# A change to a kernel

A Trainium2 kernel in Tile. Each change is traced through the code before it is run; then its result is given, and at the end why.

## The inputs

From the reference program:

~~~python
D_MODEL = 1024
BATCH = 1
SEQ = 512
DEPTH = 2
GRID_W = 64
NA_HEADS = 8
NA_HEAD_DIM = 64
NA_WIDTH = NA_HEADS * NA_HEAD_DIM
NA_WIN_R = 8
NA_WIN_C = 16
DA_HEADS = 4
DA_HEAD_DIM = 64
DA_V_DIM = 2 * DA_HEAD_DIM
DA_WIDTH = DA_HEADS * DA_V_DIM
MIX_WIDTH = NA_WIDTH + DA_WIDTH
IN_COLS = 4 * NA_WIDTH + 4 * DA_WIDTH
Q_BLOCK = 128
T5_BUCKETS = 32
T5_MAX_EXACT = 8
T5_MAX_DIST = 128
NORM_EPS = 1e-6
SUBLN_EPS = 1e-5
kernel_name = "hybrid_natten_diffattn_encoder"
_drawn_inputs = setup_inputs
def setup_inputs(seed: int = 0) -> dict:
    key = jax.random.key(seed)
    ks = jax.random.split(key, 12)
    f32 = jnp.float32
    x = jax.random.normal(ks[0], (BATCH, SEQ, D_MODEL), f32)
    norm_g = 1.0 + 0.01 * jax.random.normal(ks[1], (DEPTH, D_MODEL), f32)
    w_in = jax.random.normal(ks[2], (DEPTH, D_MODEL, IN_COLS), f32) * D_MODEL ** -0.5
    na_rpb = 0.1 * jax.random.normal(ks[3], (DEPTH, NA_HEADS, 2 * NA_WIN_R - 1, 2 * NA_WIN_C - 1), f32)
    lambda_q1 = 0.1 * jax.random.normal(ks[4], (DEPTH, DA_HEAD_DIM), f32)
    lambda_k1 = 0.1 * jax.random.normal(ks[5], (DEPTH, DA_HEAD_DIM), f32)
    lambda_q2 = 0.1 * jax.random.normal(ks[6], (DEPTH, DA_HEAD_DIM), f32)
    lambda_k2 = 0.1 * jax.random.normal(ks[7], (DEPTH, DA_HEAD_DIM), f32)
    subln_g = 1.0 + 0.01 * jax.random.normal(ks[8], (DEPTH, DA_V_DIM), f32)
    t5_table = 0.1 * jax.random.normal(ks[9], (T5_BUCKETS, DA_HEADS), f32)
    w_out = jax.random.normal(ks[10], (DEPTH, MIX_WIDTH, D_MODEL), f32) * MIX_WIDTH ** -0.5
    final_g = 1.0 + 0.01 * jax.random.normal(ks[11], (D_MODEL,), f32)
    return {"x": x, "norm_g": norm_g, "w_in": w_in, "na_rpb": na_rpb,
            "lambda_q1": lambda_q1, "lambda_k1": lambda_k1,
            "lambda_q2": lambda_q2, "lambda_k2": lambda_k2,
            "subln_g": subln_g, "t5_table": t5_table,
            "w_out": w_out, "final_g": final_g}
def setup_inputs(seed=0):
    import zlib
    import numpy as np
    out = dict(_drawn_inputs(seed))
    spreads = {}
    factors = {'norm_g': 5.848, 'na_rpb': 7.171, 'lambda_q1': 2.965, 'subln_g': 8.0, 'final_g': 5.654}
    for name, (base, spread) in spreads.items():
        noise = np.random.default_rng([zlib.crc32(name.encode()), seed]).standard_normal(out[name].shape)
        drawn = base * np.exp(spread * noise) if base else spread * noise
        out[name] = __import__('jax').numpy.asarray(drawn.astype(out[name].dtype))
    for name, factor in factors.items():
        out[name] = (out[name] * factor).astype(out[name].dtype)
    return out
~~~

## The kernel

This version passes the check below.

~~~python
import math
from contextlib import ExitStack
import concourse.bass as bass
import concourse.tile as tile
from concourse import mybir
from concourse.masks import make_identity
from concourse._compat import with_exitstack
F32 = mybir.dt.float32
F32R = mybir.dt.float32r
AF = mybir.ActivationFunctionType
ALU = mybir.AluOpType
PSUM = bass.MemoryType.PSUM
DRAM = bass.MemoryType.DRAM
P = 128
S = 512
D = 1024
DEPTH = 2
KC = D // P
ROWS = 8
GW = 64
NB = 4
C8 = 8
HW = S + 64
NEG_BIG = 1e30
W4_BUFS = 6
WARM = (7, 2)
WRAW_BUFS = 2
QK_BUFS = 4
ORDER = ("VB0", "QB0", "QB1", "VB1", "QB2", "GB0", "QB3", "VA0", "QA0", "GB1",
         "QA1", "VA1", "QA2", "QA3", "GA0", "GA1")
FILL_B = 5400
FILL_A = 7200
A_TILES = ((0, 1), (1, 1), (2, 1), (0, 3))
A_PV = ((1, 128, 128, 0, 128), (3, 640, 256, 256, 128), (0, 0, 768, 0, 384), (2, 384, 128, 128, 128))
NA_BLOCKS = ((0, (0, 1, 2, 3)), (1, (0, 1, 2, 3)), (3, (2, 3, 0, 1)))
UNITS = tuple(u + str(i) for u in ("VB", "VA", "QB", "QA", "GB", "GA") for i in range(4 if u[0] == "Q" else 2))
T5_EDGES = (1, 2, 3, 4, 5, 6, 7, 8, 12, 16, 23, 32, 46, 64, 91, 512)
def _view(t, off, dims):
    return bass.AP(tensor=t.tensor, offset=t.offset + off, ap=[list(t.ap[0])] + [list(d) for d in dims])
@with_exitstack
def hybrid_encoder(ctx: ExitStack, tc: tile.TileContext, x, norm_g, w_in, na_rpb,
                   lambda_q1, lambda_k1, lambda_q2, lambda_k2,
                   subln_g, t5_table, w_out, final_g, out):
    nc = tc.nc
    const = ctx.enter_context(tc.tile_pool(name="const", bufs=1))
    big = ctx.enter_context(tc.tile_pool(name="big", bufs=2))
    wp = ctx.enter_context(tc.tile_pool(name="wp", bufs=2))
    qk = ctx.enter_context(tc.tile_pool(name="qk", bufs=2))
    w4 = ctx.enter_context(tc.tile_pool(name="w4", bufs=W4_BUFS))
    ypool = ctx.enter_context(tc.tile_pool(name="ypool", bufs=4))
    work = ctx.enter_context(tc.tile_pool(name="work", bufs=2))
    small = ctx.enter_context(tc.tile_pool(name="small", bufs=6))
    dram = ctx.enter_context(tc.tile_pool(name="dram", bufs=1, space=DRAM))
    ps_p = ctx.enter_context(tc.tile_pool(name="ps_p", bufs=3, space=PSUM))
    ps_s = ctx.enter_context(tc.tile_pool(name="ps_s", bufs=2, space=PSUM))
    ps_t = ctx.enter_context(tc.tile_pool(name="ps_t", bufs=2, space=PSUM))
    ps_v = ctx.enter_context(tc.tile_pool(name="ps_v", bufs=1, space=PSUM))
    V, A, G, T = nc.vector, nc.scalar, nc.gpsimd, nc.tensor
    g_first = w4.tile([1, D], F32, name="g_row", tag="w4k")
    A.dma_start(out=g_first, in_=norm_g[0:1, :])
    ident = const.tile([P, P], F32, name="ident")
    make_identity(nc, ident)
    nhalf = const.tile([P, NB], F32, name="nhalf")
    G.memset(nhalf, -0.5)
    ones_r = const.tile([P, 2], F32R, name="ones_r")
    A.activation(out=ones_r, in_=nhalf[:, 0:2], func=AF.Copy, scale=-2.0)
    one_row = const.tile([1, P], F32, name="one_row")
    V.memset(one_row, 1.0)
    def load_raw(src, hf):
        r = wp.tile([P, 4, 256], F32, name="wraw", bufs=WRAW_BUFS)
        nc.sync.dma_start(out=r.rearrange("p k c -> p (k c)"), in_=src[hf])
        return r
    soon = []
    class Weights:
        def __init__(self, seq):
            self.seq = seq
            self.raw = {}
            self.work = []
            self.ready = {}
            self.taken = 0
        def load(self, n, hf):
            if n < len(self.seq):
                self.raw[n, hf] = load_raw(self.seq[n][0], hf)
        def queue(self, n):
            if n >= len(self.seq):
                return
            if self.seq[n][1]:
                wh, wl = (qk.tile([P, 4, S], F32R, name="kt", bufs=2).rearrange("p k (a c) -> p (k a) c", a=2)
                          for _ in range(2))
            else:
                wh = wp.tile([P, KC, 256], F32R, name="wh")
                wl = wp.tile([P, KC, 256], F32R, name="wl")
            self.ready[n] = (wh, wl)
            def hi(i):
                r = self.raw[n, i // 2]
                A.copy(out=wh[:, 2 * i:2 * i + 2, :], in_=r[:, 2 * (i % 2):2 * (i % 2) + 2, :])
            def lo(i):
                r = self.raw[n, i // 2]
                ks = slice(2 * i, 2 * i + 2)
                V.tensor_tensor(out=wl[:, ks, :], in0=r[:, 2 * (i % 2):2 * (i % 2) + 2, :],
                                in1=wh[:, ks, :].bitcast(F32), op=ALU.subtract)
                if i % 2:
                    self.load(n + 1, i // 2)
            for i in range(5):
                self.work.append((n, [lambda i=i: lo(i - 1)] * (i > 0) + [lambda i=i: hi(i)] * (i < 4)))
        def piece(self):
            while soon:
                soon.pop(0)()
            if self.work:
                for f in self.work.pop(0)[1]:
                    f()
        def take(self, ahead=1):
            n = self.taken
            self.taken += 1
            while self.work and self.work[0][0] <= n:
                self.piece()
            for i in range(ahead):
                self.queue(max(self.ready) + 1)
            return self.ready.pop(n) if len(self.ready) > 1 else self.ready[n]
    def bias_b(h):
        y = work.tile([P, 560], F32, name="yb")
        nc.sync.dma_start(out=y, in_=t5_table[h])
        return y
    def bias_a(l, h):
        ba = work.tile([P, 12 * 64], F32, name="ba")
        nc.sync.dma_start(out=ba, in_=na_rpb[l, h])
        return ba
    def lambda_load(l):
        lv = work.tile([P, 4, 64], F32, name="lv", tag="s2", bufs=3)
        for i, t in enumerate((lambda_q1, lambda_k1, lambda_q2, lambda_k2)):
            nc.gpsimd.dma_start(out=lv[:, i, :], in_=t[l:l + 1, :].broadcast_to([P, 64]))
        sg = const.tile([P, 1], F32, name=f"sg{l}")
        nc.gpsimd.dma_start(out=sg, in_=subln_g[l:l + 1, :].rearrange("o d -> d o"))
        return lv, sg
    def lambdas(l, lv, sg):
        pr = work.tile([P, 2, 64], F32, name="pr", tag="s2", bufs=3)
        V.tensor_tensor(out=pr, in0=lv[:, 0::2, :], in1=lv[:, 1::2, :], op=ALU.mult)
        sm = small.tile([P, 2], F32, name="sm", bufs=1)
        V.tensor_reduce(out=sm, in_=pr, axis=mybir.AxisListType.X, op=ALU.add)
        A.activation(out=sm, in_=sm, func=AF.Exp)
        lam_init = 0.8 - 0.6 * math.exp(-0.3 * l)
        nlam = const.tile([P, 1], F32, name=f"nlam{l}")
        V.tensor_tensor(out=nlam, in0=sm[:, 1:2], in1=sm[:, 0:1], op=ALU.subtract)
        V.tensor_scalar_add(nlam, nlam, -lam_init)
        V.tensor_scalar_mul(sg, sg, 0.5 * (1.0 - lam_init))
        return nlam, sg
    def split(ps, oh, ol):
        A.copy(out=oh, in_=ps)
        V.tensor_tensor(out=ol, in0=ps, in1=oh.bitcast(F32), op=ALU.subtract)
    def rstd(ss):
        rs = small.tile([P, 1], F32, name="rs")
        G.tensor_tensor(out=rs, in0=ss, in1=nhalf[:, 0:1], op=ALU.pow)
        return rs
    def norm_stat(xt):
        junk = w4.tile([P, D], F32, name="w4k")
        ss = small.tile([P, 1], F32, name="ss")
        A.activation(out=junk, in_=xt, func=AF.Square, scale=1.0 / 32, accum_out=ss)
        G.tensor_scalar_add(ss, ss, 1e-6)
        return junk, rstd(ss)
    def spread(row):
        gps = [ps_s.tile([P, S], F32, name="st") for _ in range(2)]
        for i, gp in enumerate(gps):
            T.matmul(out=gp, lhsT=one_row, rhs=row[:, i * S:(i + 1) * S], start=True, stop=True)
        return gps
    def norm_scale(xt, gps, xn, rs):
        for hf in range(2):
            cs = slice(hf * S, (hf + 1) * S)
            V.scalar_tensor_tensor(out=xn[:, cs], in0=xt[:, cs], scalar=rs, in1=gps[hf],
                                   op0=ALU.mult, op1=ALU.mult)
    def norm_turn(t, xn):
        c0 = 64 + t * P
        for hf in range(2):
            pt = ps_t.tile([P, 4, P], F32, name="pt")
            for i in range(4):
                kc = 4 * hf + i
                T.transpose(out=pt[:, i, :], in_=xn[:, kc * P:(kc + 1) * P], identity=ident)
            ks = slice(4 * hf, 4 * hf + 4)
            split(pt, hTh[:, ks, c0:c0 + P], hTl[:, ks, c0:c0 + P])
        if t == NB - 1:
            for z in (hTh, hTl):
                nc.sync.dma_start(out=z[:, :, 0:64].bitcast(F32), in_=z[:, :, S:HW].bitcast(F32))
    def norm_apply(t, xt, gps, xn, rs):
        norm_scale(xt, gps, xn, rs)
        norm_turn(t, xn)
    def proj_fm(w, col, c0, done):
        wh, wl = w
        pp = ps_p.tile([P, S], F32, name="pp")
        cs = slice(col, col + P)
        n = 0
        for a, b in ((wh, hTh), (wh, hTl), (wl, hTh)):
            for kc in range(KC):
                T.matmul(out=pp, lhsT=a[:, kc, cs], rhs=b[:, kc, c0:c0 + S],
                         start=(n == 0), stop=(n == 3 * KC - 1))
                n += 1
                if n == 3 * KC:
                    done(pp)
                yield 230
    def proj_tm(w, c0, done):
        wh, wl = w
        pp = ps_p.tile([P, S], F32, name="pp")
        n = 0
        for kc in range(KC):
            for a, b in ((kh, wh), (kh, wl), (kl, wh)):
                T.matmul(out=pp[:, 0:256], lhsT=a[kc][:, c0:c0 + P], rhs=b[:, kc, :],
                         start=(n == 0), stop=(n == 3 * KC - 1))
                n += 1
                if n == 3 * KC:
                    done(pp)
                yield 118
    def evac_q(pp):
        res = []
        for m in range(2):
            q = qk.tile([P, S], F32R, name="qs", bufs=QK_BUFS)
            src = pp[64 * m:64 * m + 64, :]
            A.activation(out=q[0:64], in_=src, func=AF.Copy, scale=0.125)
            V.scalar_tensor_tensor(out=q[64:128], in0=src, scalar=0.125, in1=q[0:64].bitcast(F32),
                                   op0=ALU.mult, op1=ALU.subtract)
            res.append(q)
        return res
    def evac_k(pp, natural, direct=False):
        kt = qk.tile([P, 4, S], F32R, name="kt", bufs=2)
        for m in range(2):
            src = pp[64 * m:64 * m + 64, :]
            if natural:
                src = src.rearrange("p (b r c) -> p b r c", r=ROWS, c=C8)
            for p0 in (0, 64) if direct else (0,):
                kh, kl = kt[p0:p0 + 64, m, :], kt[p0:p0 + 64, 2 + m, :]
                if natural:
                    kh, kl = (z.rearrange("p (r b c) -> p b r c", r=ROWS, c=C8) for z in (kh, kl))
                A.copy(out=kh, in_=src)
                V.tensor_tensor(out=kl, in0=src, in1=kh.bitcast(F32), op=ALU.subtract)
        if not direct:
            soon.append(lambda: A.dma_start(out=kt[64:128].bitcast(F32), in_=kt[0:64].bitcast(F32)))
        return [(kt[:, m, :], kt[:, 2 + m, :]) for m in range(2)]
    def evac_gate(pp):
        th = work.tile([P, S], F32, name="th", bufs=2)
        A.activation(out=th, in_=pp, func=AF.Tanh, scale=0.5)
        u = work.tile([P, S], F32, name="u", bufs=2)
        V.scalar_tensor_tensor(out=u, in0=th, scalar=1.0, in1=pp, op0=ALU.add, op1=ALU.mult)
        return u
    late, later, turns = [], [], []
    def run(jobs):
        while jobs:
            jobs.pop(0)()
    def attn_b(h, q, k, vt, yb, nlam, sg, yout, fill, finished):
        pair = {}
        def weigh(qp):
            if qp == 0:
                pair["pv"] = ps_v.tile([P, S], F32, name="pv")
            pv, (ph, pl) = pair["pv"], pair[qp]
            n = 0
            for kt in range(4):
                for vs, pp in ((0, ph), (0, pl), (1, ph)):
                    T.matmul(out=pv[:, qp * 256:(qp + 1) * 256], lhsT=vt[:, kt, h % 2, vs, :], rhs=pp[:, kt, :],
                             start=(n == 0), stop=(n == 11))
                    n += 1
            if qp == 1:
                close(pv)
        def close(pv):
            sq, su = (work.tile([64, S], F32, name=nm, tag="s2", bufs=3) for nm in ("sq", "su"))
            A.activation(out=sq, in_=pv[0:64], func=AF.Square)
            A.activation(out=su, in_=pv[64:P], func=AF.Square)
            V.tensor_tensor(out=sq, in0=sq, in1=su, op=ALU.add)
            A.activation(out=yout, in_=pv, func=AF.Copy, scale=sg)
            sr = work.tile([P, S], F32R, name="sr", tag="s2", bufs=3)
            A.copy(out=sr[0:64], in_=sq)
            V.tensor_tensor(out=sr[64:P], in0=sq, in1=sr[0:64].bitcast(F32), op=ALU.subtract)
            later.append(lambda: head_norm(pv, sr))
        def head_norm(pv, sr):
            T.matmul(out=pv[0:2, :], lhsT=ones_r, rhs=sr, start=True, stop=True)
            row = work.tile([1, S], F32, name="row", tag="th", bufs=2)
            V.tensor_scalar(out=row, in0=pv[0:1, :], scalar1=1.0 / P, scalar2=1e-5, op0=ALU.mult, op1=ALU.add)
            ms = small.tile([P, 4], F32, name="ms")
            nc.gpsimd.dma_start(out=ms, in_=row.rearrange("o (p a) -> o p a", a=4))
            rs = small.tile([P, 4], F32, name="rsb")
            G.tensor_tensor(out=rs, in0=ms, in1=nhalf, op=ALU.pow)
            rs_d = dram.tile([1, S], F32, name="rs_d", bufs=2)
            nc.gpsimd.dma_start(out=rs_d.rearrange("o (p a) -> (o p) a", a=4), in_=rs)
            rb = work.tile([P, S], F32, name="rb", tag="u", bufs=2)
            nc.gpsimd.dma_start(out=rb, in_=rs_d.broadcast_to([P, S]))
            G.tensor_tensor(out=yout, in0=yout, in1=rb, op=ALU.mult)
            finished()
        for qt in range(4):
            qp, qi = divmod(qt, 2)
            if qi == 0:
                pair[qp] = [w4.tile([P, 4, 256], F32R, name=nm, tag="w4k") for nm in ("pth", "ptl")]
            e = w4.tile([P, 2, S], F32, name="w4k")
            mn = small.tile([P, 2], F32, name="mn")
            z = small.tile([P, 2], F32, name="z")
            sts = []
            for m in range(2):
                st = ps_s.tile([P, S], F32, name="st")
                sts.append(st)
                for i in range(2):
                    T.matmul(out=st, lhsT=q[m][:, qt * P:(qt + 1) * P], rhs=k[m][i], start=(i == 0), stop=(i == 1))
            for m, st in enumerate(sts):
                lt = work.tile([P, S], F32, name="lt", bufs=2)
                V.tensor_tensor_reduce(out=lt, in0=st, in1=yb[:, 48 - 16 * qt:560 - 16 * qt],
                                       scale=-1.0, scalar=3e38, op0=ALU.add, op1=ALU.min,
                                       accum_out=mn[:, m:m + 1])
                A.activation(out=e[:, m, :].rearrange("p (b r c) -> p b r c", r=ROWS, c=C8),
                             in_=lt.rearrange("p (r b c) -> p b r c", r=ROWS, c=C8),
                             func=AF.Exp, bias=mn[:, m:m + 1], scale=-1.0, accum_out=z[:, m:m + 1])
            fill(700)
            run(later)
            W.piece()
            fill(800)
            run(turns)
            rz = small.tile([P, 2], F32, name="rz")
            V.reciprocal(out=rz, in_=z)
            A.activation(out=e[:, 0, :], in_=e[:, 0, :], func=AF.Copy, scale=rz[:, 0:1])
            V.tensor_scalar_mul(rz[:, 1:2], rz[:, 1:2], nlam)
            V.scalar_tensor_tensor(out=e[:, 0, :], in0=e[:, 1, :], scalar=rz[:, 1:2], in1=e[:, 0, :],
                                   op0=ALU.mult, op1=ALU.add)
            W.piece()
            fill(1800)
            run(late)
            W.piece()
            fill(FILL_B - 3300)
            def turn(e=e, qp=qp, qi=qi):
                pt = ps_t.tile([P, 4, P], F32, name="pt")
                for kt in range(4):
                    T.transpose(out=pt[:, kt, :], in_=e[:, 0, kt * P:(kt + 1) * P], identity=ident)
                split(pt, *(z[:, :, qi * P:(qi + 1) * P] for z in pair[qp]))
                if qi == 1:
                    late.append(lambda: weigh(qp))
            turns.append(turn)
    def attn_a(hd, half, q, k, vt, ba, s_out, fill, finished):
        et = w4.tile([P, 4, 256], F32, name="ea", tag="w4k")
        ptt = []
        z = small.tile([P, 4], F32, name="za")
        mn = small.tile([P, 4], F32, name="mna")
        rz = small.tile([P, 4], F32, name="rza")
        sts, es = [], []
        for j, (k0, dk) in enumerate(A_TILES):
            if j % 2 == 0:
                sts.append(ps_s.tile([P, S], F32, name="st"))
            st = sts[-1][:, (j % 2) * 256:(j % 2) * 256 + 256]
            for i in range(2):
                T.matmul(out=st, lhsT=q[:, j * P:(j + 1) * P],
                         rhs=k[i].rearrange("p (t c) -> p t c", c=P)[:, k0:k0 + dk + 1:dk, :],
                         start=(i == 0), stop=(i == 1))
        for j in range(4):
            st = sts[j // 2][:, (j % 2) * 256:(j % 2) * 256 + 256]
            e = et[:, j, :]
            es.append(e)
            i0 = (0, 4, 4, 8)[j]
            V.tensor_tensor_reduce(out=e, in0=st, in1=ba[:, 64 * i0:64 * i0 + 256],
                                   scale=-1.0, scalar=3e38, op0=ALU.add, op1=ALU.min, accum_out=mn[:, j:j + 1])
            A.activation(out=e, in_=e, func=AF.Exp, bias=mn[:, j:j + 1], scale=-1.0, accum_out=z[:, j:j + 1])
        fill(700)
        run(later)
        W.piece()
        fill(800)
        run(turns)
        for j in range(0, 4, 2):
            V.reciprocal(out=rz[:, j:j + 2], in_=z[:, j:j + 2])
            V.tensor_scalar_mul(es[j], es[j], rz[:, j:j + 1])
            A.activation(out=es[j + 1], in_=es[j + 1], func=AF.Copy, scale=rz[:, j + 1:j + 2])
        W.piece()
        fill(2600)
        run(late)
        W.piece()
        fill((FILL_A - 4100) // 2)
        W.piece()
        fill((FILL_A - 4100) // 2)
        def turn():
            ptt.extend(w4.tile([P, 8, P], F32R, name=nm, tag="w4k") for nm in ("pth", "ptl"))
            for g in range(2):
                pt = ps_t.tile([P, 4, P], F32, name="pt")
                for i in range(4):
                    T.transpose(out=pt[:, i, :], in_=es[2 * g + i // 2][:, (i % 2) * P:(i % 2 + 1) * P], identity=ident)
                split(pt, *(z[:, 4 * g:4 * g + 4, :] for z in ptt))
            late.append(weigh)
        turns.append(turn)
        def weigh():
            pv = ps_v.tile([P, S], F32, name="pv")
            for n, (t, o, d, q0, dq) in enumerate(A_PV):
                for i, pp in enumerate(ptt):
                    T.matmul(out=_view(pv, q0, [[dq, 2], [1, P]]), lhsT=vt[:, t, hd % 4, :],
                             rhs=_view(pp, o, [[d, 2], [1, P]]),
                             start=(n == 0 and i == 0), stop=(n == 3 and i == 1))
            tmp = work.tile([P, S], F32, name="tmpa", tag="s2", bufs=3)
            lo = 64 * half
            hi = 64 - lo
            A.activation(out=tmp[lo:lo + 64], in_=pv[hi:hi + 64], func=AF.Copy, scale=0.5)
            V.scalar_tensor_tensor(out=s_out[lo:lo + 64], in0=pv[lo:lo + 64], scalar=0.5, in1=tmp[lo:lo + 64],
                                   op0=ALU.mult, op1=ALU.add)
            finished()
    seq = []
    for l in range(DEPTH):
        seq += [(w_in[l, UNITS.index(u)], False) for u in ORDER if u in UNITS]
        seq += [(w_out[l, i], i == 3) for i in range(4)]
    W = Weights(seq)
    def norm_gain(src):
        g = w4.tile([P, D], F32, name="g_bc", tag="w4k")
        nc.sync.dma_start(out=g, in_=src.broadcast_to([P, D]))
        return [g[:, 0:S], g[:, S:D]]
    xs_d = dram.tile([NB, P, D], F32, name="xs_d")
    def x_load(t):
        xi = ypool.tile([P, D], F32, name="y")
        nc.sync.dma_start(out=xi, in_=x[t])
        return xi
    def behind(i, p):
        if p is not None:
            tc.add_manual_dep(i, p, mybir.DependencyInfo(mybir.DependencyClass.NoSync,
                                                         mybir.DependencyReason.DATA), reason="order")
    def pinned(start):
        last = {}
        for i in nc.cur_bb.bb.instructions[start:]:
            behind(i, last.get(i.engine))
            last[i.engine] = i.name
        return last
    def held(start, last):
        for i in nc.cur_bb.bb.instructions[start:]:
            behind(i, last.get(i.engine))
    mark = len(nc.cur_bb.bb.instructions)
    xt = [x_load(0)]
    raws = [load_raw(W.seq[0][0], 0)]
    xt.append(x_load(1))
    raws.append(load_raw(W.seq[0][0], 1))
    xt += [x_load(t) for t in range(2, NB)]
    hTh, hTl = (const.tile([P, KC, HW], F32R, name=nm) for nm in ("hTh", "hTl"))
    def warm(n):
        wm = ps_v.tile([P, S], F32, name="pv")
        for i in range(n):
            T.matmul(out=wm[:, 0:P], lhsT=ident, rhs=ident, start=True, stop=True)
    warm(WARM[0])
    gps = spread(g_first)
    warm(WARM[1])
    kh = [hTh[:, i] for i in range(KC)]
    kl = [hTl[:, i] for i in range(KC)]
    w = [wp.tile([P, KC, 256], F32R, name=nm) for nm in ("wh", "wl")]
    lo, hi = slice(0, 4), slice(4, 8)
    def conv0(ks, r):
        A.copy(out=w[0][:, ks, :], in_=r)
        G.tensor_tensor(out=w[1][:, ks, :], in0=r, in1=w[0][:, ks, :].bitcast(F32), op=ALU.subtract)
    ns = [norm_stat(xt[0])]
    conv0(lo, raws[0])
    ns.append(norm_stat(xt[1]))
    norm_apply(0, xt[0], gps, *ns[0])
    conv0(hi, raws[1])
    ns.append(norm_stat(xt[2]))
    vb0 = big.tile([P, NB, 2, 2, P], F32R, name="v")
    def vb0_evac(t, pp):
        split(pp[:, 0:256].rearrange("p (h d) -> p h d", h=2), vb0[:, t, :, 0, :], vb0[:, t, :, 1, :])
    for hf in range(2):
        W.load(1, hf)
    W.queue(1)
    W.taken = 1
    def vb0_part(pp, t, hs, b, first):
        for k0 in (0, 4):
            for h in hs:
                for kc in range(k0, k0 + 4):
                    T.matmul(out=pp[:, 0:256], lhsT=h[kc][:, 64 + t * P:64 + t * P + P], rhs=b[:, kc, :],
                             start=(first and h is kh and kc == 0), stop=(not first and kc == KC - 1))
    for t in range(NB):
        pp = ps_p.tile([P, S], F32, name="pp")
        vb0_part(pp, t, (kh, kl), w[0], True)
        if t + 1 < NB:
            norm_apply(t + 1, xt[t + 1], gps, *ns[t + 1])
        vb0_part(pp, t, (kh,), w[1], False)
        if t == 0:
            ns.append(norm_stat(xt[3]))
        if t:
            W.piece()
            W.piece()
        vb0_evac(t, pp)
    loads = [lambda_load(l) for l in range(DEPTH)]
    lams = []
    for l in range(DEPTH):
        yp = {i: ypool.tile([P, 2, S], F32, name="y") for i in (2, 3, 0, 1)}
        ys = [yp[i // 2][:, i % 2, :] for i in range(8)]
        vs = {"VB0": vb0} if l == 0 else {}
        qks, gate, out_done = {}, {}, {}
        def finished(c, parts):
            out_done[c] = out_done.get(c, 0) + 1
            if out_done[c] == parts:
                out_done[c] = True
                gated(c)
        def gated(c):
            if out_done.get(c) is True and c in gate:
                G.tensor_tensor(out=ys[c], in0=ys[c], in1=gate.pop(c), op=ALU.mult)
        def keep_gate(c, pp):
            gate[c] = evac_gate(pp)
            gated(c)
        def unit(u):
            kind, i = u[:2], int(u[2])
            if u in vs:
                return
            w = W.take()
            if kind in ("VB", "VA"):
                nh, c0 = (2, 64) if kind == "VB" else (4, 0)
                v = big.tile([P, NB, nh, 2, 256 // nh], F32R, name="v")
                for t in range(NB):
                    yield from proj_tm(w, c0 + t * P, lambda pp, t=t: split(
                        pp[:, 0:256].rearrange("p (h d) -> p h d", h=nh), v[:, t, :, 0, :], v[:, t, :, 1, :]))
                vs[u] = v
            elif kind in ("QB", "QA"):
                qq = []
                yield from proj_fm(w, 0, 64, lambda pp: qq.extend(evac_q(pp)))
                nat = kind == "QB"
                yield from proj_fm(w, P, 64 if nat else 0, lambda pp: qks.update({u: (qq, evac_k(pp, nat, u == "QB0"))}))
            else:
                c = 2 * i + (4 if kind == "GB" else 0)
                for m in range(2):
                    yield from proj_fm(w, m * P, 64, lambda pp, m=m: keep_gate(c + m, pp))
        def units():
            for u in ORDER:
                yield from unit(u)
        flow = units()
        def fill(ns):
            while ns > 0:
                step = next(flow, None)
                if step is None:
                    return
                ns -= step
        def fill_with_weights(ns):
            while ns > 0:
                W.piece()
                fill(min(ns, 2300))
                ns -= 2300
        if l:
            fill_with_weights(48 * 118)
            turn()
            fill_with_weights(48 * 118)
        fill_with_weights(24 * 230)
        if l == 0:
            lams = [lambdas(i, *loads[i]) for i in range(DEPTH)]
        yb = bias_b(0)
        fill_with_weights(24 * 230)
        nlam, sg = lams[l]
        fill_with_weights(24 * 230)
        for h in range(4):
            b, yb = yb, (bias_b(h + 1) if h < 3 else None)
            if h == 3:
                ba = bias_a(l, 0)
            attn_b(h, *qks["QB%d" % h], vs["VB%d" % (h // 2)], b, nlam, sg, ys[4 + h], fill,
                   lambda h=h: finished(4 + h, 1))
        yTh, yTl = ([None] * 4, [None] * 4)
        def y_split(c):
            i = c // 2
            if c % 2 == 0:
                for z, nm in ((yTh, "yTh"), (yTl, "yTl")):
                    z[i] = w4.tile([P, 2, S], F32R, name=nm, tag="yT" if i > 1 else "w4k", bufs=4 if i > 1 else W4_BUFS)
            split(ys[c], yTh[i][:, c % 2, :], yTl[i][:, c % 2, :])
        for hd in range(8):
            b, ba = ba, (bias_a(l, hd + 1) if hd < 7 else None)
            p, half = divmod(hd, 2)
            q, k = qks["QA%d" % p]
            if hd >= 4:
                y_split(hd)
            attn_a(hd, half, q[half], k[half], vs["VA%d" % (p // 2)].rearrange("p t h s d -> p t h (s d)"),
                   b, ys[p], fill, lambda p=p: finished(p, 2))
        fill(1 << 30)
        run(later)
        run(turns)
        last = l == DEPTH - 1
        xt = [None] * NB
        def residual(t):
            if l == 0:
                xt[t] = x_load(t)
            else:
                xt[t] = ypool.tile([P, D], F32, name="y")
                nc.sync.dma_start(out=xt[t], in_=xs_d[t])
        residual(0)
        residual(1)
        sst = small.tile([P, NB, 2], F32, name="sst", bufs=1)
        def half_k(z):
            return z.rearrange("p (k a) c -> p k (a c)", a=2)
        def out_part(pp, t, half, ws):
            wh, wl = ws
            for kc in range(4):
                k = 4 * (1 - half) + kc
                for i, (a, b) in enumerate(((yTh, wh), (yTh, wl), (yTl, wh))):
                    T.matmul(out=pp, lhsT=a[k // 2][:, k % 2, t * P:(t + 1) * P], rhs=b[:, kc, :],
                             start=(half + kc + i == 0), stop=(half == 1 and kc == 3 and i == 2))
                W.piece() if kc % 2 else None
        def out_sum(pp, t, un):
            cs = slice(un * S, (un + 1) * S)
            V.tensor_tensor(out=xt[t][:, cs], in0=pp, in1=xt[t][:, cs], op=ALU.add)
            A.activation(out=pp, in_=xt[t][:, cs], func=AF.Square, scale=1.0 / 32,
                         accum_out=sst[:, t, un:un + 1])
            if last:
                V.tensor_tensor(out=xn[t][:, cs], in0=xt[t][:, cs], in1=gps[un], op=ALU.mult)
        pps = [ps_p.tile([P, S], F32, name="pp") for _ in range(3)]
        ws = [half_k(z) for z in W.take()]
        out_part(pps[0], 0, 0, ws)
        run(late)
        out_part(pps[1], 1, 0, ws)
        for c in (0, 1):
            y_split(c)
        out_part(pps[2], 2, 0, ws)
        for c in (2, 3):
            y_split(c)
        residual(2)
        residual(3)
        gps = norm_gain(final_g.rearrange("(o d) -> o d", o=1) if last else norm_g[l + 1:l + 2, :])
        xn = [x2[:, i, :] for x2 in [big.tile([P, 2, D], F32, name="xn", tag="v") for _ in range(2)] for i in range(2)]
        pps.append(ps_v.tile([P, S], F32, name="pv"))
        out_part(pps[3], 3, 0, ws)
        ws = [half_k(z) for z in W.take(2)]
        for t in range(NB):
            out_part(pps[t], t, 1, ws)
            out_sum(pps[t], t, 0)
        ws = [[half_k(z) for z in W.take(0)]]
        ws.append([half_k(z) for z in W.take()])
        for t in range(NB):
            pp = ps_p.tile([P, S], F32, name="pp")
            for half in range(2):
                out_part(pp, t, half, ws[half])
            out_sum(pp, t, 1)
            ss = small.tile([P, 1], F32, name="ss")
            V.tensor_scalar(out=ss, in0=sst[:, t, 0:1], scalar1=sst[:, t, 1:2], scalar2=1e-6,
                            op0=ALU.add, op1=ALU.add)
            rs = rstd(ss)
            if last:
                A.activation(out=xn[t][:, 0:384], in_=xn[t][:, 0:384], func=AF.Copy, scale=rs)
                V.tensor_scalar_mul(xn[t][:, 384:D], xn[t][:, 384:D], rs)
                for p0 in (0, 64):
                    nc.sync.dma_start(out=out[t, p0:p0 + 64], in_=xn[t][p0:p0 + 64])
            else:
                norm_scale(xt[t], gps, xn[t], rs)
                nc.sync.dma_start(out=xs_d[t], in_=xt[t])
                if t:
                    norm_turn(t - 1, xn[t - 1])
        turn = None if last else lambda z=xn[NB - 1]: norm_turn(NB - 1, z)
    pinned(mark)
_INS = ['x', 'norm_g', 'w_in', 'na_rpb', 'lambda_q1', 'lambda_k1', 'lambda_q2', 'lambda_k2',
        'subln_g', 't5_table', 'w_out', 'final_g']
_OUTS = [((4, 128, 1024), 'float32')]
def _blocked(x):
    return x.reshape(8, 8, 8, 1024).transpose(1, 0, 2, 3).reshape(4, 128, 1024)
def _raster(y):
    return y.reshape(8, 8, 8, 1024).transpose(1, 0, 2, 3).reshape(1, 512, 1024)
def _halves(w):
    k = w.shape[0] // 256
    return w.reshape(2, k, 128, w.shape[1]).transpose(0, 2, 1, 3).reshape(2, 128, 1024)
def _pack_in(w):
    import numpy as np
    base = {"VB": 3072, "VA": 1024, "GB": 3584, "GA": 1536}
    res = []
    for u in UNITS:
        i, c = int(u[2]), base.get(u[:2])
        if c is None:
            c = (2048 if u[1] == "B" else 0) + 128 * i
            res.append(_halves(np.concatenate([w[:, c:c + 128], w[:, c + 512:c + 640]], axis=1)))
        else:
            res.append(_halves(w[:, c + 256 * i:c + 256 * i + 256]))
    return np.stack(res)
def _pack_out(w):
    import numpy as np
    return np.stack([_halves(w[r:r + 512, c:c + 512]) for c in (0, 512) for r in (512, 0)])
def _na_bias(rpb):
    import numpy as np
    res = np.full((8, 3, 2, 8, 8, 4, 8, 8), -NEG_BIG, np.float32)
    for n, (jq, blocks) in enumerate(NA_BLOCKS):
        for bq in range(2):
            for cq in range(8):
                c = 16 * jq + 8 * bq + cq
                cs = min(max(c - 8, 0), 48)
                for i, b in enumerate(blocks):
                    for ck in range(8):
                        k = 16 * jq - 8 + 8 * b + ck
                        if cs <= k < cs + 16:
                            for rq in range(8):
                                for rk in range(8):
                                    res[:, n, bq, rq, cq, i, rk, ck] = rpb[:, rk - rq + 7, k - c + 15]
    return res.transpose(0, 2, 3, 4, 1, 5, 6, 7).reshape(8, 128, 768)
def _t5_bias(table):
    import numpy as np
    p = np.arange(128)
    rel = np.arange(560)[None, :] - 48 - (64 * (p // 8 % 8) + 8 * (p // 64) + p % 8)[:, None]
    bucket = sum((np.abs(rel) >= e).astype(np.int64) for e in T5_EDGES) + 16 * (rel > 0)
    return np.ascontiguousarray(table[bucket].transpose(2, 0, 1))
def _layout(name, a):
    import numpy as np
    a = np.asarray(a)
    if name == "x":
        return _blocked(a[0])
    if name == "t5_table":
        return _t5_bias(a)
    per_layer = {"w_in": _pack_in, "w_out": _pack_out, "na_rpb": _na_bias}.get(name)
    return a if per_layer is None else np.stack([per_layer(z) for z in a])
def kernel(**inputs):
    import numpy as _np
    import concourse.bacc as _bacc
    import concourse.tile as _tile
    from concourse import mybir as _mybir
    from concourse.bass_utils import run_bass_kernel_spmd as _run
    nc = _bacc.Bacc("TRN2", target_bir_lowering=False, num_devices=1)
    arrays, args = {}, []
    for name in _INS:
        a = _np.ascontiguousarray(_layout(name, inputs[name]))
        arrays[f"in_{name}_dram"] = a
        args.append(nc.dram_tensor(f"in_{name}_dram", a.shape, _mybir.dt.from_np(a.dtype), kind="ExternalInput").ap())
    for i, (shape, dtype) in enumerate(_OUTS):
        dt = _mybir.dt.from_np(_np.dtype(dtype))
        args.append(nc.dram_tensor(f"out_{i}_dram", shape, dt, kind="ExternalOutput").ap())
    with _tile.TileContext(nc, schedule_with_timeline_sim=True) as tc:
        hybrid_encoder(tc, *args)
    r = _run(nc, [arrays], core_ids=[0])
    return _raster(r.results[0]["out_0_dram"])
~~~

## The check

Each version is built for the chip and then run in the instruction-level simulator with its race detector on. The run must end, and the outputs must be finite and agree with the reference within bounds. A version can fail by a data race, a semaphore race, a deadlock, NaN or inf, wrong values, a read of memory that it has not written, or a refusal by the build. The simulator fills memory that was never written with NaN and refuses most reads of bytes that still belong to an earlier tile. Tile gives a tile its slot at its first write; tiles of one tag take their slots in the order in which the code first writes them, while other ready work may be reordered; a deadlock over slots is found when the kernel is built.

## Change 1, to the kernel above

~~~diff
--- before.py
+++ after.py
@@ -27,7 +27,7 @@
 WRAW_BUFS = 2
 QK_BUFS = 4
 ORDER = ("VB0", "QB0", "QB1", "VB1", "QB2", "GB0", "QB3", "VA0", "QA0", "GB1",
-         "QA1", "VA1", "QA2", "QA3", "GA0", "GA1")
+         "QA1", "QA2", "VA1", "QA3", "GA0", "GA1")
 FILL_B = 5400
 FILL_A = 7200
 A_TILES = ((0, 1), (1, 1), (2, 1), (0, 3))
@@ -282,8 +282,6 @@
             finished()
         for qt in range(4):
             qp, qi = divmod(qt, 2)
-            if qi == 0:
-                pair[qp] = [w4.tile([P, 4, 256], F32R, name=nm, tag="w4k") for nm in ("pth", "ptl")]
             e = w4.tile([P, 2, S], F32, name="w4k")
             mn = small.tile([P, 2], F32, name="mn")
             z = small.tile([P, 2], F32, name="z")
@@ -303,6 +301,7 @@
                              func=AF.Exp, bias=mn[:, m:m + 1], scale=-1.0, accum_out=z[:, m:m + 1])
             fill(700)
             run(later)
+            run(late)
             W.piece()
             fill(800)
             run(turns)
@@ -314,10 +313,11 @@
                                    op0=ALU.mult, op1=ALU.add)
             W.piece()
             fill(1800)
-            run(late)
             W.piece()
             fill(FILL_B - 3300)
             def turn(e=e, qp=qp, qi=qi):
+                if qi == 0:
+                    pair[qp] = [w4.tile([P, 4, 256], F32R, name=nm, tag="w4k") for nm in ("pth", "ptl")]
                 pt = ps_t.tile([P, 4, P], F32, name="pt")
                 for kt in range(4):
                     T.transpose(out=pt[:, kt, :], in_=e[:, 0, kt * P:(kt + 1) * P], identity=ident)
@@ -348,22 +348,22 @@
             V.tensor_tensor_reduce(out=e, in0=st, in1=ba[:, 64 * i0:64 * i0 + 256],
                                    scale=-1.0, scalar=3e38, op0=ALU.add, op1=ALU.min, accum_out=mn[:, j:j + 1])
             A.activation(out=e, in_=e, func=AF.Exp, bias=mn[:, j:j + 1], scale=-1.0, accum_out=z[:, j:j + 1])
-        fill(700)
+        fill(400)
         run(later)
         W.piece()
-        fill(800)
+        fill(2400)
+        run(late)
+        fill(300)
         run(turns)
         for j in range(0, 4, 2):
             V.reciprocal(out=rz[:, j:j + 2], in_=z[:, j:j + 2])
             V.tensor_scalar_mul(es[j], es[j], rz[:, j:j + 1])
             A.activation(out=es[j + 1], in_=es[j + 1], func=AF.Copy, scale=rz[:, j + 1:j + 2])
         W.piece()
-        fill(2600)
-        run(late)
+        fill((FILL_A - 3100) // 2)
         W.piece()
-        fill((FILL_A - 4100) // 2)
+        fill((FILL_A - 3100) // 2)
         W.piece()
-        fill((FILL_A - 4100) // 2)
         def turn():
             ptt.extend(w4.tile([P, 8, P], F32R, name=nm, tag="w4k") for nm in ("pth", "ptl"))
             for g in range(2):
@@ -554,6 +554,7 @@
                    b, ys[p], fill, lambda p=p: finished(p, 2))
         fill(1 << 30)
         run(later)
+        run(late)
         run(turns)
         last = l == DEPTH - 1
         xt = [None] * NB
~~~

### Trace

1. The diff, hunk by hunk.
 - `ORDER`: QA2 now precedes VA1. This touches the order of `W.seq`, the `qs` tag (4 slots), `kt` (2) and `v` (2).
 - `attn_b`: the `pth`/`ptl` tiles (tag `w4k`, 6 slots) move into `turn` at `qi == 0`.
 - `attn_b`: `run(late)` moves from after `fill(1800)` to just after `run(later)`, which is before `run(turns)`.
 - `attn_a`: the fills become 400, 2400, 300, 2050, 2050. `run(late)` now precedes `run(turns)`.
 - After the head loop: an added `run(late)` before `run(turns)`.

2. Ground rule for every slot question. `pinned(mark)` at the end chains each instruction to the previous one on its engine, so each engine keeps code order. A first write that waits on a release coming later on another engine can still be served. It cannot be served if that release itself depends on the write.

3. New delays in `attn_b`. The turn of qt3 runs in the next head's qt0, at `run(turns)`, and appends `weigh(1)` to `late`. Previously that qt0's own `run(late)` followed. Now `weigh(1)` runs in the next head's qt1, `close` appends `head_norm` to `later`, and `head_norm` runs in qt2 after `fill(700)`. `finished()` for head h thus moves from qt1 to qt2 of head h+1.

4. Is `pair[qp]` set before use? Turn qt0 makes `pair[0]`, turn qt1 reuses it, and `weigh(0)` follows in qt3. Turn qt2 makes `pair[1]`. The `w4k` first writes run e0, e1, p, p, e2, e3, p, p, with about four live at a time against 6 slots. This closes.

5. Is `pv` (1 slot) safe? `head_norm` of head h runs in qt2 of h+1, and the next `weigh(0)` takes a new `pv` in qt3. At the change to `attn_a`, `head_norm` of h3 runs at hd2's `run(later)`, before hd0's `weigh` at hd2's `run(late)`. This closes.

6. Flow counts for layer 0. A Q or G unit has 48 steps of 230, a V unit 96 of 118. A `qt` takes 4+4+8+10 = 26 steps of 230, or 6+7+16+18 = 47 of 118. Attention starts with QB1 at 24.
 - h0 ends with QB2 at 27, and h1 with QB3 at 35.
 - h2 qt0 ends with VA0 at 24, and h2 qt3 with QA0 at 38.
 - h3 goes GB1 16, GB1 42, then QA1 20 and 46.

7. `v` slots: VA0 takes VB0's. VA0's first evacuation falls at the end of h2 qt0, while VB0's last reader, h1's `weigh(1)`, now comes in h2 qt1. ACT waits, but PE only has further VA0 matmuls and qt1's scores ahead of that `weigh`. Those need no later ACT result, and the `pp` and `st` slots were freed earlier. PE therefore reaches it, so this is slow but not a cycle.

8. `qs` and `kt` with the new `ORDER`. In hd0 QA2 takes 2 (after QA1's last two steps in layer 0) and reaches step 24 in hd0's last fill. Its second `qs` wants QA0's `q[1]`, which hd1's scores read later. PE reaches those scores without ACT, so the write is served. QA2's `kt` comes in hd1 after both heads' scores. VA1 reaches 96 by the end of hd2, before hd4 needs it. QA3 is done in hd4. This closes.

9. Another tag depends on `finished()`: `u = work.tile([P, S], F32, name="u", bufs=2)` and `rb = work.tile([P, S], F32, name="rb", tag="u", bufs=2)`. A gate `u` made before its head is finished stays held in `gate[c]` until `gated(c)`. In `head_norm`, `rb` is written by DMA, multiplied into `yout`, and only then does `finished()` multiply by the gate. Can two gates be held when `rb` needs a slot?

10. Layer 0. u4 (GB0 step 24) comes late in h1 qt1, and `head_norm` h0 in qt2 uses u4 + rb. u5 comes later in qt2. In h3, u6 is written in qt1. In qt2, `fill(700)` moves GB1 from 42 to 46 only, then `head_norm` h2 takes the second slot for `rb`, and u7 follows in `fill(800)`. Two slots suffice, by a margin of two matmuls.

11. Layer 1 has a different phase, since VB0 is computed in the flow. `fill_with_weights(48 * 118)` gives 20+20+10 = 50 steps. The second call gives the remaining 46 plus 2 steps of QB0. Three calls of 24 leave QB1 at 26.
 - h0: qt0 has 22 steps left, then 7 of VB1. qt1 gives VB1 54. qt2 gives 42 more, then QB2 3. qt3 gives 29.
 - h1: GB0 7, GB0 33, QB3 11, QB3 37.
 - h2: qt0 gives VA0 10 then 28. qt1 gives 75. In qt2, 6+7+8 steps finish VA0, then QA0 4 and 14. qt3 gives 40.
 - h3 qt0: 44, 48, then GB1 8 and 18. qt1: 22, 26, 34, 44. Step 24 falls in `fill(800)`, so u6 is written there.

12. h3 qt2 of layer 1: `fill(700)` takes 4 steps, 44 to 48. Step 48 calls `done(pp)`, and `keep_gate(7, pp)` writes u7. Is u6 released by then? `finished(6)` belongs to head 2, whose `weigh(1)` ran in h3 qt1 and whose `head_norm` is in `run(later)` just after this fill. So u6 is held, and u7 is held for head 3.

13. `run(later)` then calls `head_norm` for head 2. `rb` is the third live tile of a tag with two slots. Its DMA waits for u6 or u7. u6's last reader is `G.tensor_tensor(out=ys[c], in0=ys[c], in1=gate.pop(c), ...)`, which follows `yout * rb` on the same engine and also needs its result. u7 needs head 3's `head_norm`, later still. No engine can break this loop, unlike steps 7 and 8. In the old order `head_norm` of h2 ran in qt1 before u6 existed.

14. The end of a layer: `run(late)` weighs hd6, `run(turns)` queues hd7, and the old later `run(late)` weighs hd7. GA1's u2 and u3 are both held in hd7, but no `rb` follows, so that closes.

15. Weighing. The ordering moves in steps 4, 5, 7, 8 and 14 close. The cycle on tag `u` in layer 1, head 3, qt2 follows from fixed counts and does not depend on timing. The forecast is a slot deadlock, found while the kernel is built.

Verdict before the run: it deadlocks (chance of passing: 4 in 100).

### Result

The version deadlocked.

~~~text
DeadlockException: Deadlock detected!
Tile rb_4614 (needed by I-4615, InstDMACopy from kernel.py::280) is waiting for a slot of tag 'u' of pool 'work' (bufs=2); all of that tag's slots are held by u_4539, u_4603.
Tile wraw_5435 (needed by I-5436, InstDMACopy from kernel.py::71) is waiting for a slot of tag 'wraw' (without tag= or offset=, a tile's tag is its name) of pool 'wp' (bufs=2); all of that tag's slots are held by wraw_5238, wraw_5348.
Tile pv_5507 (needed by I-5508, InstMatmult from kernel.py::380) is waiting for a slot of tag 'pv' (without tag= or offset=, a tile's tag is its name) of pool 'ps_v' (bufs=1); all of that tag's slots are held by pv_5398.
If the tiles on a line above must be live at the same time, raise bufs= for their tag or give some of them another tag.
  line 701, in kernel: with _tile.TileContext(nc, schedule_with_timeline_sim=True) as tc:
~~~

## Trying a fix

Steps 11 to 13 already found this fault. In the message, `rb_4614` is head 2's `rb` of layer 1, stopped at tag `u` (bufs=2). Its holders `u_4539` and `u_4603` are gates u6 and u7, whose releases lie behind that `rb`. The waits of `wraw_5435` and `pv_5507` likely follow from it.

~~~diff
--- before.py
+++ after.py
@@ -277,5 +277,5 @@
             rs_d = dram.tile([1, S], F32, name="rs_d", bufs=2)
             nc.gpsimd.dma_start(out=rs_d.rearrange("o (p a) -> (o p) a", a=4), in_=rs)
-            rb = work.tile([P, S], F32, name="rb", tag="u", bufs=2)
+            rb = work.tile([P, S], F32, name="rb", tag="th", bufs=2)
             nc.gpsimd.dma_start(out=rb, in_=rs_d.broadcast_to([P, S]))
             G.tensor_tensor(out=yout, in0=yout, in1=rb, op=ALU.mult)
~~~

Tag `th` holds only `th` and `row`, both last read right after they are written, so `rb` finds a slot whose release precedes it in the code. Its own release precedes the next `th`. Tag `u` then holds gates alone, at most two at once by count. The size stays 2048 bytes per partition, so no space is added. What remains is a second slot fault behind this one, such as the late `v` and `qs` releases of steps 7 and 8, which recount as served. Chance of passing: 89 in 100.

The patched version passed the check.

The run confirms that with `rb` on tag `th` the kernel builds and passes the check; it was not run on a chip. It does not test the counts in the forecast one by one. The patch cures the fault and keeps every hunk of the change. A later `th` or `row`, where before it was a later `u`, may now wait for `rb`'s multiply. Another place to mend is a third slot for tag `u`, which was not run and takes 2048 more bytes per partition.

## Why change 1 failed

The deciding rule is that a slot returns only after all accesses to its tile, since Tile makes the release depend on every one of them. A new tile therefore cannot wait for a release that itself depends on that tile's write. Before the change, the `head_norm` of heads 0 to 2 of `attn_b` ran in the next head's qt1, so in layer 1 head 3 the `rb` of head 2 was written, used and followed by `finished()` before the next gates filled tag `u`.

On a chip. The build stops while the instructions are being ordered, so no program exists and nothing reaches a chip.

The trace in hindsight. The forecast of the trace was right, and steps 9 to 13 decided it.

Step 6 is terse at "GB1 16, GB1 42, then QA1 20 and 46", but true. From QA0 38, h3 qt0 adds 26 steps: 10 finish QA0, leaving GB1 at 16. qt1 gives 42, qt2 gives QA1 20 and qt3 gives QA1 46, so the list holds, one entry per qt. Step 8's "in hd0's last fill" holds for layer 0 only: in layer 1 QA1 ends with h3, so QA2 reaches step 24 one fill earlier, in the first `fill((FILL_A - 3100) // 2)`. Its conclusion does not change.

Steps 7, 8 and 14 closed the doubts on `v`, `qs`, `kt` and the end of the layer; the patched version keeps those orders and builds.

To carry over. When a change postpones the call that releases a held tile, list every tile sharing its tag and count, per layer and with that layer's own fill phase, how many are live when the postponed call first writes its own tile of that tag. If they fill the slots, the order is still sound where one holder's release does not depend on that write; it is a deadlock where every holder's release does.
